# A change to a kernel

A Trainium2 kernel in Tile. Each change is traced through the code before it is run; then its result is given, and at the end why.

## The inputs

From the reference program:

~~~python
D_MODEL = 1024
BATCH = 1
SEQ = 1024
DEPTH = 1
D_A = 512
D_B = 512
N_HEADS = 8
HEAD_DIM = 64
D_C = N_HEADS * HEAD_DIM
CONV_WIDTH = 31
CHUNK = 128
N_GROUPS_B = 4
GROUP_DIM_B = D_B // N_GROUPS_B
Q_BLOCK = 128
N_BRANCHES = 3
EPS = 1e-6
SPLIT_SIZES = (N_BRANCHES * D_MODEL, 2 * D_A, D_A, 2 * D_B, D_B, D_C, D_C, D_C, D_C, N_HEADS)
N_IN = N_BRANCHES * D_MODEL + 3 * D_A + 3 * D_B + 4 * D_C + N_HEADS
kernel_name = "hybrid_gated_conformer_gmlp_fox"
_first_inputs = setup_inputs
_narrow_inputs = setup_inputs
~~~

The reference program's inputs, by name, type and shape:

~~~text
x: float32 [1, 1024, 1024]
norm_g: float32 [1, 1024]
w_in: float32 [1, 1024, 8200]
b_gate: float32 [1, 3072]
conv_w: float32 [1, 31, 512]
conv_b: float32 [1, 512]
conv_norm_g: float32 [1, 512]
conv_norm_b: float32 [1, 512]
w_a: float32 [1, 512, 1024]
gmlp_norm_g: float32 [1, 512]
w_s: float32 [1, 4, 128, 128]
b_s: float32 [1, 4, 128]
w_b: float32 [1, 512, 1024]
q_norm_g: float32 [1, 64]
k_norm_g: float32 [1, 64]
b_f: float32 [1, 8]
w_c: float32 [1, 512, 1024]
w_out: float32 [1, 1024, 1024]
~~~

## The kernel

This version passes the check below.

~~~python
from contextlib import ExitStack
import concourse.bass as bass
import concourse.tile as tile
from concourse import mybir
from concourse.masks import make_identity
from concourse._compat import with_exitstack
F32 = mybir.dt.float32
F32R = mybir.dt.float32r
AF = mybir.ActivationFunctionType
ALU = mybir.AluOpType
PSUM = bass.MemoryType.PSUM
DRAM = bass.MemoryType.DRAM
P = 128
EPS = 1e-6
BIG = 3.0e38
NEG = -1.0e30
LINE = 128
PRIO = 4000
PLAN = (3, 2, 6, 5, 4, 3)
GAPS = (5, 5, 5, 5, 5, 5, 5, 5, 6, 10)
WARM = 15
NPRE = sum(PLAN)
TENSOR = {mybir.EngineType.PE}
START = {mybir.EngineType.PE, mybir.EngineType.Activation, mybir.EngineType.DVE, mybir.EngineType.Pool}
@with_exitstack
def trunk_kernel(ctx, tc, x, norm_g, w_in, b_gate, conv_w, conv_b, conv_norm_g, conv_norm_b,
                 w_a, gmlp_norm_g, w_s, b_s, w_b, q_norm_g, k_norm_g, b_f, w_c, w_out, out):
    nc = tc.nc
    S, D = x.shape[1], x.shape[2]
    DA = conv_b.shape[1]
    DB = gmlp_norm_g.shape[1]
    HD = q_norm_g.shape[1]
    NH = b_f.shape[1]
    DC = NH * HD
    KW = conv_w.shape[1]
    NG = w_s.shape[1]
    NT = S // P
    KC = D // P
    JA, JB, JC = DA // P, DB // P, DC // P
    HALF = 512
    NHALF = S // HALF
    G0 = 0
    A0 = 3 * D
    AZ0 = A0 + 2 * DA
    BU0 = AZ0 + DA
    BV0 = BU0 + DB
    BZ0 = BV0 + DB
    Q0 = BZ0 + DB
    K0 = Q0 + DC
    V0 = K0 + DC
    CZ0 = V0 + DC
    F0 = CZ0 + DC
    x2, w2, out2 = x[0], w_in[0], out[0]
    def f32(ap):
        return ap.bitcast(F32)
    def pool(name, bufs=1, **kw):
        c = ExitStack()
        return c, c.enter_context(tc.tile_pool(name=name, bufs=bufs, **kw))
    const = ctx.enter_context(tc.tile_pool(name="const", bufs=1))
    edge = ctx.enter_context(tc.tile_pool(name="edge", bufs=1, side="right"))
    wpool = ctx.enter_context(tc.tile_pool(name="wpool", bufs=3))
    dram = ctx.enter_context(tc.tile_pool(name="dram", bufs=1, space=DRAM))
    mm_ctx, mm = pool("mm", bufs=2, space=PSUM)
    st_ctx, stp = pool("stp", bufs=1, space=PSUM)
    h_ctx, hpool = pool("hpool")
    h_hi = hpool.tile([P, KC, S], F32R, name="h_hi")
    h_lo = hpool.tile([P, KC, S], F32R, name="h_lo")
    hT = [[t[:, kc] for kc in range(KC)] for t in (h_hi, h_lo)]
    mix_ctx, mixp = pool("mixp")
    mixT = mixp.tile([P, JB, S], F32, name="mixT")
    vo_ctx, vo = pool("vo", bufs=JC, side="right")
    vp = [vo.tile([P, NT, P], F32, name=f"v{p}", tag="vo") for p in range(JC)]
    prep_ctx, prep = pool("prep")
    cv_ctx, cv = pool("cv")
    with tc.high_priority(offset=8 * PRIO):
        nc.scalar.preload_act_table_set("natural_log_exp_and_others")
    ident = const.tile([P, P], F32, name="ident")
    make_identity(nc, ident)
    mask = const.tile([P, P], F32, name="mask")
    nc.gpsimd.memset(mask, 0.0)
    nc.gpsimd.affine_select(out=mask, in_=mask, pattern=[[-1, P]], compare_op=ALU.is_ge,
                            fill=NEG, base=0, channel_multiplier=1)
    ones_ln = const.tile([P, P], F32R, name="ones_ln")
    nc.vector.memset(f32(ones_ln), 1.0 / DA)
    ones_hd = const.tile([P, P], F32R, name="ones_hd")
    nc.vector.memset(f32(ones_hd), 0.0)
    for j in range(P // HD):
        nc.vector.memset(f32(ones_hd[j * HD:(j + 1) * HD, j * HD:(j + 1) * HD]), 1.0 / HD)
    eps = edge.tile([P, 24], F32, name="eps")[:, 0:1]
    nc.vector.memset(eps, EPS)
    NVEC = 42
    vec = const.tile([P, 2 * LINE // 4], F32, name="vec")[:, 0:NVEC]
    cwT = const.tile([P, JA, LINE // 4], F32, name="cwT")[:, :, 0:KW]
    def newton(out_, ms, y0, y2, a, eng=None):
        if eng is None:
            nc.scalar.activation(y2, y0, AF.Square)
        else:
            eng.tensor_tensor(y2, y0, y0, op=ALU.mult)
        nc.vector.scalar_tensor_tensor(a, ms, EPS, y2, op0=ALU.add, op1=ALU.mult)
        nc.vector.tensor_scalar(a, a, -0.5, 1.5, op0=ALU.mult, op1=ALU.add)
        if out_ is not None:
            nc.vector.tensor_tensor(out_, y0, a, op=ALU.mult)
    def rsqrt(out_, ms, y0, y2, a):
        nc.scalar.activation(y0, ms, AF.Ln, bias=eps)
        nc.scalar.activation(y0, y0, AF.Exp, scale=-0.5)
        newton(out_, ms, y0, y2, a)
    KH = 4
    lo_eng = [nc.gpsimd]
    def slab(src, kchunks, c0):
        out_ = []
        v = src.rearrange("(kc p) n -> p kc n", p=P)
        with tc.high_priority(offset=2 * PRIO):
            for k0 in range(0, kchunks, KH):
                raw = wpool.tile([P, KH, P], F32, name="raw", bufs=2)
                nc.sync.dma_start(out=raw, in_=v[:, k0:k0 + KH, c0:c0 + P])
                hi = wpool.tile([P, KH, P], F32R, name="w_hi")
                lo = wpool.tile([P, KH, P], F32R, name="w_lo")
                nc.scalar.copy(hi, raw)
                lo_eng[0].tensor_tensor(lo, raw, f32(hi), op=ALU.subtract)
                out_.append((hi, lo))
        return out_
    def gemm_steps(w, act, evac):
        for hf in range(NHALF):
            ps = mm.tile([P, HALF], F32, name="ps", tag="mm")
            ts = slice(hf * HALF, (hf + 1) * HALF)
            for kc in range(len(w) * KH):
                wk, k = w[kc // KH], kc % KH
                for n, (a, b) in enumerate(((0, 0), (0, 1), (1, 0))):
                    nc.tensor.matmul(ps, lhsT=wk[a][:, k, :], rhs=act[b][kc][:, ts],
                                     start=kc == 0 and n == 0, stop=kc == len(w) * KH - 1 and n == 2)
                if kc == len(w) * KH - 1:
                    evac(hf, ps, ts)
                yield
    def gemm_T(w, act, evac):
        for _ in gemm_steps(w, act, evac):
            pass
    queue, later = [], []
    def fill(n):
        while n > 0 and queue:
            if next(queue[0], 0) == 0:
                queue.pop(0)
                continue
            n -= 1
            for item in list(later):
                item[0] -= 1
                if item[0] == 0:
                    later.remove(item)
                    item[1]()
    def qk_steps(c0, gcol, res):
        w = slab(w2, KC, c0)
        qn = prep.tile([P, S], F32, name="qn", bufs=2)
        res.append(qn)
        def evac(hf, ps, ts):
            raw = qn[:, ts]
            sq = prep.tile([P, HALF], F32, name="sq")
            hi = prep.tile([P, HALF], F32R, name="sqhi")
            lo = prep.tile([P, HALF], F32R, name="sqlo")
            nc.scalar.copy(raw, ps)
            nc.scalar.activation(hi, ps, AF.Square)
            nc.scalar.activation(sq, ps, AF.Square)
            nc.vector.tensor_tensor(lo, sq, f32(hi), op=ALU.subtract)
            def stat():
                y0 = prep.tile([P, HALF], F32, name="y0")
                s2 = prep.tile([P, HALF], F32, name="s2")
                st = stp.tile([P, HALF], F32, name="st", tag="st")
                nc.tensor.matmul(st, lhsT=ones_hd, rhs=hi, start=True, stop=False)
                nc.tensor.matmul(st, lhsT=ones_hd, rhs=lo, start=False, stop=True)
                rsqrt(None, st, y0, s2, s2)
                nc.gpsimd.tensor_tensor(raw, raw, y0, op=ALU.mult)
                nc.vector.scalar_tensor_tensor(raw, raw, vec[:, gcol:gcol + 1], s2,
                                               op0=ALU.mult, op1=ALU.mult)
            later.append([7, stat])
        yield from gemm_steps(w, hT, evac)
    PADC = KW - 1
    glu_d = [dram.tile([P, S], F32, name=f"glu_d{j}") for j in range(JA)]
    acc_d = [dram.tile([P, S], F32, name=f"acc_d{j}") for j in range(JA)]
    accn_d = [dram.tile([P, S], F32, name=f"accn_d{j}") for j in range(JA)]
    glu_done = []
    def glu_steps(j):
        sig = []
        def gate_half(hf, ps, ts):
            sig.append(prep.tile([P, HALF], F32, name="gst", bufs=2))
            ins = nc.scalar.activation(sig[hf], ps, AF.Sigmoid)
            if j == JA - 1 and hf == NHALF - 1:
                with tc.issue_after(ins.ins):
                    nc.scalar.preload_act_table_set("natural_log_exp_and_others")
        def value_half(hf, ps, ts):
            ins = nc.vector.tensor_tensor(sig[hf], ps, sig[hf], op=ALU.mult)
            nc.sync.dma_start(out=glu_d[j][:, ts], in_=sig[hf])
            if hf == NHALF - 1:
                glu_done.append(j)
            if glu_done:
                pace(ins, 6 * (hf + 1))
        yield from gemm_steps(slab(w2, KC, A0 + DA + j * P), hT, gate_half)
        yield from gemm_steps(slab(w2, KC, A0 + j * P), hT, value_half)
    def conv():
        for j in range(JA):
            assert j in glu_done
            for hf in range(NHALF):
                a_in = cv.tile([P, PADC + HALF], F32, name="a_in", bufs=2)
                acc = cv.tile([P, HALF], F32, name="acc")
                if hf == 0:
                    nc.gpsimd.memset(a_in[:, 0:PADC], 0.0)
                    nc.sync.dma_start(out=a_in[:, PADC:PADC + HALF], in_=glu_d[j][:, 0:HALF])
                else:
                    nc.sync.dma_start(out=a_in, in_=glu_d[j][:, hf * HALF - PADC:(hf + 1) * HALF])
                for k in range(KW):
                    if k == 0:
                        nc.vector.tensor_scalar(acc, a_in[:, 0:HALF], cwT[:, j, 0:1], vec[:, j:j + 1],
                                                op0=ALU.mult, op1=ALU.add)
                    else:
                        nc.vector.scalar_tensor_tensor(acc, a_in[:, k:k + HALF], cwT[:, j, k:k + 1], acc,
                                                       op0=ALU.mult, op1=ALU.add)
                    if k == KW - 1:
                        nc.sync.dma_start(out=acc_d[j][:, hf * HALF:(hf + 1) * HALF], in_=acc)
                    yield
    taps = conv()
    LATE = 2 * PRIO
    def pace(ins, n):
        for _ in range(n):
            with tc.issue_after(ins.ins), tc.high_priority(offset=-LATE):
                if next(taps, 0) == 0:
                    return
    wnat = w2.rearrange("(kc p) n -> p kc n", p=P)
    cT_d = dram.tile([NH, S], F32, name="cT_d")
    GATES = [(bi, d) for bi in (2, 1, 0) for d in range(KC) if (bi, d) != (0, 0)]
    gpre = {g: dram.tile([P, S], F32, name=f"gpre{n}") for n, g in enumerate(GATES[:NPRE])}
    def gate_pre(n):
        bi, d = GATES[n]
        def evac(hf, ps, ts):
            st = prep.tile([P, HALF], F32, name="gst", bufs=2)
            nc.scalar.copy(st, ps)
            nc.sync.dma_start(out=gpre[bi, d][:, ts], in_=st)
        yield from gemm_steps(slab(w2, KC, G0 + bi * D + d * P), hT, evac)
    with ExitStack() as ph:
        p0 = ph.enter_context(tc.tile_pool(name="p0", bufs=1))
        p0x = ph.enter_context(tc.tile_pool(name="p0x", bufs=2))
        ps0 = ph.enter_context(tc.tile_pool(name="ps0", bufs=3, space=PSUM))
        NV = DC + NH
        NVP = DC + LINE // 4
        N1 = DC // 2
        gb = p0.tile([P, D], F32, name="gb", tag="gbw")
        bfb = p0.tile([P, LINE // 4], F32, name="bfb")[:, 0:NH]
        fz = p0.tile([P, NT, NH], F32, name="fz")
        def load_x(i):
            xts.append(p0x.tile([P, D], F32, name="xt", bufs=4))
            nc.sync.dma_start(out=xts[i], in_=x2[i * P:(i + 1) * P, :])
        class Weights:
            def __init__(self, c0, n, f0=None):
                self.hi, self.lo, self.raw = [], [], []
                self.n = n if f0 is None else NV
                most = mixT.rearrange("p j s -> p (j s)")[:, 0:(KC - 1) * NV].rearrange("p (k n) -> p k n", n=NV)
                last = p0x.tile([P, NVP], F32, name="wv", bufs=1)
                if f0 is not None:
                    nc.sync.dma_start(out=most[:, :, n:NV], in_=wnat[:, 0:KC - 1, f0:f0 + NH])
                    nc.sync.dma_start(out=last[:, n:NV], in_=wnat[:, KC - 1, f0:f0 + NH])
                for kc in range(KC):
                    wv = most[:, kc] if kc < KC - 1 else last
                    nc.sync.dma_start(out=wv[:, 0:n], in_=wnat[:, kc, c0:c0 + n])
                    self.raw.append(wv[:, 0:self.n])
            def split(self, kc, eng):
                hi = p0x.tile([P, NVP], F32R, name="wv_hi", bufs=KC)[:, 0:self.n]
                lo = p0x.tile([P, NVP], F32R, name="wv_lo", bufs=KC)[:, 0:self.n]
                nc.scalar.copy(hi, self.raw[kc])
                eng.tensor_tensor(lo, self.raw[kc], f32(hi), op=ALU.subtract)
                self.hi.append(hi)
                self.lo.append(lo)
        xts = []
        junk = prep.tile([P, D], F32, name="junk", tag="qn", bufs=2)
        def norm(i, r, pieces):
            xt = xts[i]
            nc.scalar.activation(junk, xt, AF.Square, scale=float(D) ** -0.5, accum_out=r[:, 4:5])
            yield
            nc.scalar.activation(r[:, 0:1], r[:, 4:5], AF.Ln, bias=eps)
            yield
            nc.scalar.activation(r[:, 0:1], r[:, 0:1], AF.Exp, scale=-0.5)
            yield
            newton(r[:, 3:4], r[:, 4:5], r[:, 0:1], r[:, 1:2], r[:, 2:3], nc.vector)
            for c in range(0, D, D // pieces):
                cs = slice(c, c + D // pieces)
                nc.vector.scalar_tensor_tensor(xt[:, cs], xt[:, cs], r[:, 3:4], gb[:, cs], op0=ALU.mult, op1=ALU.mult)
            yield
        def trans(i):
            for j in range(KC // 4):
                tp = ps0.tile([P, 4, P], F32, name="tp")
                for k in range(4):
                    kc = j * 4 + k
                    nc.tensor.transpose(tp[:, k, :], xts[i][:, kc * P:(kc + 1) * P], ident)
                dst = (slice(None), slice(4 * j, 4 * j + 4), slice(i * P, (i + 1) * P))
                nc.scalar.copy(h_hi[dst], tp)
                nc.vector.tensor_tensor(h_lo[dst], tp, f32(h_hi[dst]), op=ALU.subtract)
                yield
        def prod(i, w, lag=0):
            pa = ps0.tile([P, HALF], F32, name="pa", bufs=2)
            pb = mm.tile([P, HALF], F32, name="pb", tag="mm")
            ts = slice(i * P, (i + 1) * P)
            done = 0
            for kc in range(KC):
                todo = [(kc, h_hi, w.hi), (kc, h_lo, w.hi)]
                todo += [(k, h_hi, w.lo) for k in range(max(kc - lag, 0), KC if kc == KC - 1 else kc - lag + 1)]
                for k, a, b in todo:
                    st, sp = done == 0, done == 3 * KC - 1
                    done += 1
                    nc.tensor.matmul(pa[:, 0:N1], lhsT=a[:, k, ts], rhs=b[k][:, 0:N1], start=st, stop=sp)
                    nc.tensor.matmul(pb[:, 0:NV - N1], lhsT=a[:, k, ts], rhs=b[k][:, N1:NV], start=st, stop=sp)
                if kc < KC - 1:
                    yield
            for p in range(JC):
                src = (pa, pb)[p // 2][:, (p % 2) * P:(p % 2 + 1) * P]
                (nc.scalar.copy if p % 2 else nc.vector.tensor_copy)(vp[p][:, i, :], src)
            nc.vector.tensor_tensor(fz[:, i, :], pb[:, N1:N1 + NH], bfb, op=ALU.add)
            yield
        def steps(*gens):
            for g in gens:
                next(g)
        def stat():
            return p0x.tile([P, 5], F32, name="r", bufs=NT)
        with tc.high_priority(offset=8 * PRIO), tc.manual_schedule(engines=START):
            wz = prep.tile([P, HALF], F32R, name="wz", tag="sqlo")
            nc.vector.memset(f32(wz), 0.0)
            wu = stp.tile([P, HALF], F32, name="wu", tag="st")
            load_x(0)
            nc.sync.dma_start(out=gb, in_=norm_g[0:1, :].broadcast_to([P, D]))
            load_x(1)
            wv = Weights(V0, DC, F0)
            nc.sync.dma_start(out=bfb, in_=b_f[0:1, :].broadcast_to([P, NH]))
            load_x(2)
            load_x(3)
            for _ in range(WARM):
                nc.tensor.matmul(wu, lhsT=wz[:, 0:P], rhs=wz, start=True, stop=True)
            ns = [norm(i, stat(), 4 if i == 0 else 2) for i in range(NT)]
            ts_ = [trans(i) for i in range(NT)]
            ps_ = [prod(i, wv, 2 if i == 0 else 0) for i in range(NT)]
            steps(ns[0], ns[0], ns[0], ns[1], ns[0])
            wv.split(0, nc.vector)
            steps(ns[1], ts_[0], ns[1], ts_[0])
            wv.split(1, nc.gpsimd)
            steps(ps_[0], ps_[0], ns[1])
            wv.split(2, nc.gpsimd)
            wv.split(3, nc.vector)
            steps(ps_[0], ps_[0])
            wv.split(4, nc.gpsimd)
            wv.split(5, nc.vector)
            steps(ps_[0])
            wv.split(6, nc.gpsimd)
            wv.split(7, nc.vector)
            steps(ts_[1], ts_[1], ns[2], ns[2], ns[2])
            steps(ps_[0], ps_[1], ps_[0], ps_[1], ns[2], ps_[0], ps_[1], ps_[1], ps_[1], ts_[2], ts_[2], ps_[1])
            for i in range(2, NT):
                if i + 2 < NT:
                    load_x(i + 2)
                if i + 1 < NT:
                    steps(ns[i + 1], ns[i + 1], ns[i + 1])
                steps(ps_[i - 1], ps_[i - 1])
                steps(*[ps_[i]] * 3)
                if i + 1 < NT:
                    steps(ns[i + 1], ps_[i], ps_[i], ts_[i + 1], ts_[i + 1], ps_[i])
                else:
                    steps(*[ps_[i]] * 5)
        order = tc.manual_schedule(engines=TENSOR)
        order.__enter__()
        qk0 = []
        queue += [glu_steps(j) for j in range(JA)]
        fill(2 * KC)
        rows = p0.tile([NVEC, P], F32, name="rows")
        nc.vector.memset(rows, 0.0)
        nc.sync.dma_start(out=rows[0:4], in_=conv_b[0].rearrange("(j p) -> j p", p=P))
        nc.sync.dma_start(out=rows[4:8], in_=conv_norm_g[0].rearrange("(j p) -> j p", p=P))
        nc.sync.dma_start(out=rows[8:12], in_=conv_norm_b[0].rearrange("(j p) -> j p", p=P))
        nc.sync.dma_start(out=rows[12:36], in_=b_gate[0].rearrange("(j p) -> j p", p=P))
        for j in range(2):
            nc.sync.dma_start(out=rows[36:37, j * HD:(j + 1) * HD], in_=q_norm_g[0:1, :])
            nc.sync.dma_start(out=rows[37:38, j * HD:(j + 1) * HD], in_=k_norm_g[0:1, :])
        nc.sync.dma_start(out=rows[38:42], in_=gmlp_norm_g[0].rearrange("(j p) -> j p", p=P))
        cw = p0x.tile([KW, DA], F32, name="cw", tag="wv", bufs=1)
        nc.sync.dma_start(out=cw, in_=conv_w[0])
        pv_ = ps0.tile([P, 4, P], F32, name="pv_", tag="tp")
        nc.tensor.transpose(pv_[:, 0, 0:NVEC], rows, ident[0:NVEC, 0:NVEC])
        nc.vector.tensor_copy(vec, pv_[:, 0, 0:NVEC])
        pc_ = ps0.tile([P, 4, P], F32, name="pc_", tag="tp")
        for j in range(JA):
            nc.tensor.transpose(pc_[:, j, 0:KW], cw[:, j * P:(j + 1) * P], ident[0:KW, 0:KW])
        nc.vector.tensor_copy(cwT, pc_[:, 0:JA, 0:KW])
        lt = [p0.tile([P, NT, NH], F32, name=f"lt{n}") for n in range(4)]
        nc.vector.scalar_tensor_tensor(lt[0], fz, -1.0, fz, op0=ALU.mult, op1=ALU.max)
        nc.scalar.activation(lt[0], lt[0], AF.Exp, scale=-1.0)
        nc.vector.tensor_scalar(lt[1], lt[0], 2.0, None, op0=ALU.add)
        nc.vector.reciprocal(lt[1], lt[1])
        nc.vector.tensor_tensor(lt[1], lt[0], lt[1], op=ALU.mult)
        nc.vector.tensor_tensor(lt[2], lt[1], lt[1], op=ALU.mult)
        nc.vector.tensor_scalar(lt[3], lt[2], 1.0 / 17, None, op0=ALU.mult)
        for n in (15, 13, 11, 9, 7, 5, 3):
            nc.vector.scalar_tensor_tensor(lt[3], lt[3], 1.0 / n, lt[2], op0=ALU.add, op1=ALU.mult)
        nc.vector.scalar_tensor_tensor(lt[3], lt[3], 1.0, lt[1], op0=ALU.add, op1=ALU.mult)
        nc.vector.tensor_scalar(lt[0], fz, 0.0, None, op0=ALU.min)
        nc.vector.scalar_tensor_tensor(lt[3], lt[3], -2.0, lt[0], op0=ALU.mult, op1=ALU.add)
        lfT = p0x.tile([NH, S], F32, name="lfT", tag="xt", bufs=4)
        zer = p0x.tile([NH, S], F32, name="zer", tag="xt", bufs=4)
        nc.gpsimd.memset(zer, 0.0)
        fill(KC)
        for q in range(2):
            pf = ps0.tile([P, 4, P], F32, name="pf", tag="tp")
            for k in range(4):
                nc.tensor.transpose(pf[0:NH, k, :], lt[3][:, 4 * q + k, :], ident)
            nc.vector.tensor_copy(lfT[:, q * HALF:(q + 1) * HALF], pf[0:NH].rearrange("p a b -> p (a b)"))
        cT = p0x.tile([NH, S], F32, name="cT", tag="xt", bufs=4)
        nc.vector.tensor_tensor_scan(out=cT, data0=lfT, data1=zer, initial=0.0, op0=ALU.add, op1=ALU.add)
        nc.vector.tensor_scalar(cT, cT, -float(HD) ** 0.5, None, op0=ALU.mult)
        nc.sync.dma_start(out=cT_d, in_=cT)
        bsb = p0.tile([P, NG, P], F32, name="bsb")
        wsT = p0.tile([P, NG, 2, P], F32R, name="wsT", tag="gbw")
        nc.sync.dma_start(out=bsb.rearrange("p g t -> p (g t)"),
                          in_=b_s[0].rearrange("g t -> (g t)")[None, :].broadcast_to([P, NG * P]))
        ws = p0x.tile([P, NG, P], F32, name="ws", tag="xt", bufs=4)
        nc.sync.dma_start(out=ws, in_=w_s[0].rearrange("g t s -> t g s"))
        nc.gpsimd.affine_select(out=ws, in_=ws, pattern=[[0, NG], [-1, P]], compare_op=ALU.is_ge,
                                fill=0.0, base=0, channel_multiplier=1)
        fill(KC)
        tw = ps0.tile([P, NG, P], F32, name="tw", tag="tp")
        for g in range(NG):
            nc.tensor.transpose(tw[:, g, :], ws[:, g, :], ident)
        nc.scalar.copy(wsT[:, :, 0, :], tw)
        nc.vector.tensor_tensor(wsT[:, :, 1, :], tw, f32(wsT[:, :, 0, :]), op=ALU.subtract)
        fill(1000)
        gates = iter(range(NPRE))
        queue += [qk_steps(Q0, 36, qk0), qk_steps(K0, 37, qk0)] + [gate_pre(next(gates)) for _ in range(PLAN[0])]
        wb = Weights(BV0, DB)
        for kc in range(KC):
            wb.split(kc, nc.vector if kc % 3 else nc.gpsimd)
        def mixing(i):
            ts = slice(i * P, (i + 1) * P)
            tv = ps0.tile([P, HALF], F32, name="tv", tag="pa", bufs=2)
            for kc in range(KC):
                for n, (a, b) in enumerate(((h_hi, wb.hi), (h_hi, wb.lo), (h_lo, wb.hi))):
                    nc.tensor.matmul(tv, lhsT=a[:, kc, ts], rhs=b[kc][:, 0:DB],
                                     start=kc == 0 and n == 0, stop=kc == KC - 1 and n == 2)
            r = p0x.tile([P, 5], F32, name="gr")
            nc.scalar.activation(mixT[:, :, ts], tv.rearrange("p (g t) -> p g t", g=NG), AF.Square,
                                 scale=float(DB) ** -0.5, accum_out=r[:, 4:5])
            rsqrt(r[:, 3:4], r[:, 4:5], r[:, 0:1], r[:, 1:2], r[:, 2:3])
            vg = p0x.tile([P, 2, DB], F32R, name="vg", tag="xt", bufs=4)
            nc.scalar.activation(vg[:, 0], tv, AF.Copy, scale=r[:, 3:4])
            ins = nc.vector.scalar_tensor_tensor(vg[:, 1], tv, r[:, 3:4], f32(vg[:, 0]), op0=ALU.mult,
                                                 op1=ALU.subtract)
            pace(ins, 3)
            yield
            for g0 in range(0, NG, 2):
                pm = ps0.tile([P, 2, 2, P], F32, name="pm", tag="tp")
                for gg in range(2):
                    g = g0 + gg
                    for z in range(2):
                        nc.tensor.matmul(pm[:, gg].rearrange("p a t -> p (a t)"), lhsT=vg[:, z, g * P:(g + 1) * P],
                                         rhs=wsT[:, g].rearrange("p a t -> p (a t)"), start=z == 0, stop=z == 1)
                for gg in range(2):
                    g = g0 + gg
                    dst, gain = mixT[:, g, ts], vec[:, 38 + g:39 + g]
                    nc.vector.scalar_tensor_tensor(dst, pm[:, gg, 1], gain, bsb[:, g], op0=ALU.mult, op1=ALU.add)
                    ins = nc.vector.scalar_tensor_tensor(dst, pm[:, gg, 0], gain, dst, op0=ALU.mult, op1=ALU.add)
            pace(ins, 3)
            yield
        ms = [mixing(i) for i in range(NT)]
        for i in range(NT):
            next(ms[i])
            fill(KC - 2)
            if i:
                next(ms[i - 1])
            fill(2)
        fill(6)
        next(ms[NT - 1])
    with ExitStack() as ph:
        stk = ph.enter_context(tc.tile_pool(name="stk", bufs=2))
        pp = ph.enter_context(tc.tile_pool(name="pp", bufs=3))
        g1 = ph.enter_context(tc.tile_pool(name="g1", bufs=1))
        ps_s = ph.enter_context(tc.tile_pool(name="ps_s", bufs=2, space=PSUM))
        ps_t = ph.enter_context(tc.tile_pool(name="ps_t", bufs=2, space=PSUM))
        ps_v = ph.enter_context(tc.tile_pool(name="ps_v", bufs=1, space=PSUM))
        NPHI, NPLO = 2, 2
        phis = [g1.tile([P, 5, P], F32R, name=f"phi{n}") for n in range(NPHI)]
        plos = [g1.tile([P, 5, P], F32R, name=f"plo{n}") for n in range(NPLO)]
        for t in phis + plos:
            nc.gpsimd.memset(f32(t[:, 0, :]), 0.0)
        kls = [g1.tile([P, S], F32R, name=f"kl{e}") for e in range(2)]
        for e, t in enumerate(kls):
            nc.gpsimd.memset(f32(t[(1 - e) * HD:(2 - e) * HD]), 0.0)
        turn = [0, 0]
        def stack(e, qn, kn):
            own = slice(e * HD, (e + 1) * HD)
            oth = slice((1 - e) * HD, (2 - e) * HD)
            kl = kls[e]
            ka = stk.tile([P, S], F32R, name="ka")
            qa = stk.tile([P, S], F32R, name="qa")
            nc.scalar.copy(ka[own], kn[own])
            nc.scalar.copy(ka[oth], kn[own])
            nc.vector.tensor_copy(qa[own], qn[own])
            for hf in range(NHALF):
                ts = slice(hf * HALF, (hf + 1) * HALF)
                nc.gpsimd.tensor_tensor(qa[oth, ts], qn[own, ts], f32(qa[own, ts]), op=ALU.subtract)
            for hf in range(NHALF):
                ts = slice(hf * HALF, (hf + 1) * HALF)
                nc.gpsimd.tensor_tensor(kl[own, ts], kn[own, ts], f32(ka[own, ts]), op=ALU.subtract)
            return qa, ka, kl, own
        def head_v(h):
            vc = stk.tile([P, NT, 2 * HD], F32R, name="vc")
            vsrc = vp[h // 2][:, :, (h % 2) * HD:(h % 2 + 1) * HD]
            nc.scalar.copy(vc[:, :, 0:HD], vsrc)
            nc.gpsimd.tensor_tensor(vc[:, :, HD:2 * HD], vsrc, f32(vc[:, :, 0:HD]), op=ALU.subtract)
            return vc
        prs, cbs, heads = {}, {}, {}
        def score(h, g, q):
            qa, ka, kl, _ = heads[h][0]
            t = 2 * g + q
            if t == NT - 1:
                cbs[h] = [pp.tile([P, HALF], F32, name=f"cb{n}", bufs=2 - n) for n in range(NHALF)]
                for n, cb in enumerate(cbs[h]):
                    nc.sync.dma_start(out=cb, in_=cT_d[h:h + 1, n * HALF:(n + 1) * HALF].broadcast_to([P, HALF]))
            kl_ = (t + 1) * P
            qs = slice(t * P, (t + 1) * P)
            pt = pp.tile([P, S if g % 2 else S - 2 * P], F32, name=f"pt{g % 2}", bufs=2)
            nm = pp.tile([P, 8], F32, name="nm", bufs=6)
            cb = cbs[h][kl_ > HALF]
            own = slice(t * P % HALF, t * P % HALF + P)
            nc.gpsimd.tensor_tensor(cb[:, own], cb[:, own], mask, op=ALU.add)
            spans = [(0, min(kl_, HALF))] + ([(HALF, kl_ - HALF)] if kl_ > HALF else [])
            for ci, (c0, n) in enumerate(spans):
                w = max(256, n)
                cs = slice(c0, c0 + w)
                s = ps_s.tile([P, HALF], F32, name="s")
                nc.tensor.matmul(s[:, 0:w], lhsT=qa[:, qs], rhs=ka[:, cs], start=True, stop=False)
                nc.tensor.matmul(s[:, 0:w], lhsT=qa[:, qs], rhs=kl[:, cs], start=False, stop=True)
                nc.vector.tensor_tensor_reduce(out=pt[:, c0:c0 + n], in0=s[:, 0:n], in1=cbs[h][ci][:, 0:n],
                                               scale=-float(HD) ** -0.5,
                                               scalar=nm[:, ci - 1:ci] if ci else BIG, op0=ALU.add,
                                               op1=ALU.min, accum_out=nm[:, ci:ci + 1])
            ci = len(spans) - 1
            nc.scalar.activation(pt[:, 0:kl_], pt[:, 0:kl_], AF.Exp, bias=nm[:, ci:ci + 1], scale=-1.0,
                                 accum_out=nm[:, 2:3])
            nc.vector.reciprocal(nm[:, 3:4], nm[:, 2:3])
            nc.gpsimd.tensor_scalar(pt[:, 0:kl_], pt[:, 0:kl_], nm[:, 3:4], 1.0, op0=ALU.mult, op1=ALU.mult)
            prs[h, g, q] = pt
        def turned(h, g, k2):
            blocks = [(2 * k2, 0), (2 * k2, 1)] + ([(2 * k2 + 1, 0)] if k2 < g else []) + [(2 * k2 + 1, 1)]
            n = len(blocks)
            tp = ps_t.tile([P, 4, P], F32, name="tpp")
            for b, (kb, q) in enumerate(blocks):
                nc.tensor.transpose(tp[:, b, :], prs[h, g, q][:, kb * P:(kb + 1) * P], ident)
            phi = phis[turn[0] % NPHI]
            plo = plos[turn[1] % NPLO]
            turn[0] += 1
            turn[1] += 1
            nc.scalar.copy(phi[:, 1:n + 1], tp[:, 0:n])
            ins = nc.vector.tensor_tensor(plo[:, 1:n + 1], tp[:, 0:n], f32(phi[:, 1:n + 1]), op=ALU.subtract)
            pace(ins, 2)
            return phi, plo
        def weigh(h, g, k2, parts):
            vc = heads[h][1]
            if k2 == 0:
                heads[h][3] = ps_v.tile([P, HALF], F32, name="o")
            o = heads[h][3]
            for kk in range(2):
                kb = 2 * k2 + kk
                src = slice(1, 3) if kk == 0 else slice(3, 5) if k2 < g else slice(0, 4, 3)
                for z, part in enumerate(parts):
                    nc.tensor.matmul(o[:, 0:2 * P], lhsT=vc[:, kb, :], rhs=part[:, src, :],
                                     start=kb == 0 and z == 0, stop=kb == 2 * g + 1 and z == 1)
            if k2 == g:
                own, oT = heads[h][0][3], heads[h][2]
                ob = pp.tile([HD, 2 * P], F32, name="ob", bufs=2)
                nc.scalar.copy(ob, o[HD:2 * HD, 0:2 * P])
                nc.vector.tensor_tensor(oT[own, 2 * g * P:(2 * g + 2) * P], o[0:HD, 0:2 * P], ob, op=ALU.add)
        def u_slab(j):
            yield from gemm_steps(slab(w2, KC, BU0 + j * P), hT, lambda hf, ps, ts: nc.vector.tensor_tensor(
                mixT[:, j, ts], ps, mixT[:, j, ts], op=ALU.mult))
        oTs = []
        qks = [qk0] + [[] for _ in range(JC - 1)]
        def ready(h):
            with tc.high_priority(offset=PRIO):
                if h % 2 == 0:
                    oTs.append(vo.tile([P, S], F32, name=f"oT{h // 2}", tag="vo"))
                heads[h] = [stack(h % 2, *qks[h // 2]), head_v(h), oTs[h // 2], None]
        def early(fn, *args):
            with tc.high_priority(offset=PRIO):
                return fn(*args)
        queue += [gate_pre(next(gates)) for _ in range(PLAN[1])]
        fill(7)
        ready(0)
        fill(14)
        early(score, 0, 3, 1)
        fill(4)
        early(score, 0, 3, 0)
        fill(9)
        for p in range(JC):
            if p < JC - 1:
                queue += [qk_steps(Q0 + (p + 1) * P, 36, qks[p + 1]), qk_steps(K0 + (p + 1) * P, 37, qks[p + 1])]
            queue += [gate_pre(next(gates)) for _ in range(PLAN[p + 2])]
        queue += [u_slab(j) for j in range(JB)]
        SCORES = {0: (2, 1), 1: (2, 0), 4: (1, 1), 5: (1, 0), 6: (0, 1), 7: (0, 0), 8: (3, 1), 9: (3, 0)}
        places = [(h, g, k2) for h in range(NH) for g in reversed(range(NT // 2)) for k2 in range(g + 1)]
        PH = len(places) // NH
        parts = {}
        for n in range(len(places) + 2):
            if n >= 2:
                early(weigh, *places[n - 2], parts.pop(n - 2))
            if n == len(places):
                fill(6)
                continue
            if n > len(places):
                continue
            parts[n] = early(turned, *places[n])
            h, at = places[n][0], n % PH
            first = GAPS[at] // 2 if at < PH - 1 else GAPS[at] // 4
            fill(first)
            if at in SCORES:
                g, q = SCORES[at]
                if g < NT // 2 - 1 or h + 1 < NH:
                    early(score, h if g < NT // 2 - 1 else h + 1, g, q)
            if (h % 2 or h == 0) and h + 1 < NH and at == 4:
                ready(h + 1)
            if h % 2 and h + 1 < NH and at == 9:
                ready(h + 2)
            fill(GAPS[at] - first)
        fill(1000)
    for _ in taps:
        pass
    cv_ctx.close()
    prep_ctx.close()
    st_ctx.close()
    mm_ctx.close()
    mm_ctx, mm = pool("mm6", bufs=6, space=PSUM)
    st_ctx, stp = pool("stp2", bufs=2, space=PSUM)
    lo_eng[0] = nc.vector
    NBR = 3 * JA
    br_ctx, br = pool("br", bufs=NBR, side="right")
    gp_ctx, gp = pool("gp", bufs=3, side="right")
    pt_ctx, ptp = pool("ptp", bufs=KC + 1 - JC, side="right")
    zp_ctx, zp = pool("zp", bufs=2, side="right")
    def gated(dst, j, c0, src):
        for b in dst:
            b.append(br.tile([P, S], F32R, name="br", tag="br"))
        def evac(hf, ps, ts):
            z = zp.tile([P, HALF], F32, name="z")
            a = src(hf, ts)
            nc.scalar.activation(z, ps, AF.Silu)
            nc.vector.tensor_tensor(a, a, z, op=ALU.mult)
            nc.scalar.copy(dst[0][j][:, ts], a)
            nc.vector.tensor_tensor(dst[1][j][:, ts], a, f32(dst[0][j][:, ts]), op=ALU.subtract)
        yield from gemm_steps(slab(w2, KC, c0 + j * P), hT, evac)
    part = []
    def gate(bi, d, dst):
        bias = vec[:, 12 + bi * KC + d:13 + bi * KC + d]
        if (bi, d) in gpre:
            for hf in range(NHALF):
                nc.sync.dma_start(out=dst[hf], in_=gpre[bi, d][:, hf * HALF:(hf + 1) * HALF])
                nc.scalar.activation(dst[hf], dst[hf], AF.Sigmoid, bias=bias)
        else:
            gemm_T(slab(w2, KC, G0 + bi * D + d * P), hT,
                   lambda hf, ps, ts: nc.scalar.activation(dst[hf], ps, AF.Sigmoid, bias=bias))
    def gate_tiles():
        return [gp.tile([P, HALF], F32, name="gt") for _ in range(NHALF)]
    def merge_steps(bi, d, b, wm, gt=None, after=None):
        if gt is None:
            gt = gate_tiles()
            gate(bi, d, gt)
        def evac(hf, ps, ts):
            if len(part) == d:
                part.append(vo.tile([P, S], F32, name=f"part{d}", tag="vo") if d < JC else
                            ptp.tile([P, S], F32, name=f"part{d}", tag="pt"))
            if bi == 2:
                nc.vector.tensor_tensor(part[d][:, ts], ps, gt[hf], op=ALU.mult)
            else:
                nc.vector.tensor_tensor(gt[hf], ps, gt[hf], op=ALU.mult)
                nc.vector.tensor_tensor(part[d][:, ts], part[d][:, ts], gt[hf], op=ALU.add)
            if after is not None:
                after(d, ts)
        yield from gemm_steps(slab(wm[0], len(b[0]), d * P), b, evac)
    cc, bb, ab = ([], []), ([], []), ([], [])
    queue += [gated(cc, j, CZ0, lambda hf, ts, j=j: oTs[j][:, ts]) for j in range(JC)]
    queue += [gated(bb, j, BZ0, lambda hf, ts, j=j: mixT[:, j, ts]) for j in range(2)]
    queue += [merge_steps(2, d, cc, w_c) for d in range(KC)]
    fill(6)
    with ExitStack() as ph:
        QT = 256
        n2 = ph.enter_context(tc.tile_pool(name="n2", bufs=1))
        def norm_steps(q):
            ts = slice(q * QT, (q + 1) * QT)
            acc = n2.tile([P, JA, QT], F32, name="acq", bufs=2)
            for j in range(JA):
                nc.sync.dma_start(out=acc[:, j], in_=acc_d[j][:, ts])
            for rnd in range(2):
                sm = n2.tile([P, QT], F32, name="nsum", bufs=2)
                if rnd == 0:
                    nc.gpsimd.tensor_tensor(sm, acc[:, 0], acc[:, 1], op=ALU.add)
                    for j in range(2, JA):
                        nc.gpsimd.tensor_tensor(sm, sm, acc[:, j], op=ALU.add)
                else:
                    nc.scalar.activation(sm, acc[:, 0], AF.Square)
                    for j in range(1, JA):
                        s2 = n2.tile([P, QT], F32, name="ns2")
                        nc.scalar.activation(s2, acc[:, j], AF.Square)
                        nc.vector.tensor_tensor(sm, sm, s2, op=ALU.add)
                hi = n2.tile([P, QT], F32R, name="nhi")
                lo = n2.tile([P, QT], F32R, name="nlo")
                nc.scalar.copy(hi, sm)
                nc.vector.tensor_tensor(lo, sm, f32(hi), op=ALU.subtract)
                yield
                st = stp.tile([P, HALF], F32, name="st2", tag="st")[:, 0:QT]
                nc.tensor.matmul(st, lhsT=ones_ln, rhs=hi, start=True, stop=False)
                nc.tensor.matmul(st, lhsT=ones_ln, rhs=lo, start=False, stop=True)
                if rnd == 0:
                    for j in range(JA):
                        nc.vector.tensor_tensor(acc[:, j], acc[:, j], st, op=ALU.subtract)
            y = [n2.tile([P, QT], F32, name=f"ny{n}") for n in range(2)]
            rsqrt(y[0], st, y[0], y[1], y[1])
            for j in range(JA):
                nc.vector.tensor_tensor(acc[:, j], acc[:, j], y[0], op=ALU.mult)
                nc.scalar.activation(acc[:, j], acc[:, j], AF.Silu,
                                     bias=vec[:, 8 + j:9 + j], scale=vec[:, 4 + j:5 + j])
                nc.sync.dma_start(out=accn_d[j][:, ts], in_=acc[:, j])
        for q in range(S // QT):
            for _ in norm_steps(q):
                fill(16)
    fill(1000)
    an_ctx, anp = pool("anp", bufs=3)
    def norm_half(j):
        def src(hf, ts):
            a = anp.tile([P, HALF], F32, name="an")
            nc.sync.dma_start(out=a, in_=accn_d[j][:, ts])
            return a
        return src
    queue += [gated(bb, j, BZ0, lambda hf, ts, j=j: mixT[:, j, ts]) for j in range(2, JB)]
    queue += [gated(ab, j, AZ0, norm_half(j)) for j in range(2)]
    queue += [merge_steps(1, d, bb, w_b) for d in range(KC)]
    queue += [gated(ab, j, AZ0, norm_half(j)) for j in range(2, JA)]
    fill(1000)
    last = gate_tiles()
    gate(0, 0, last)
    zp_ctx.close()
    an_ctx.close()
    mix_ctx.close()
    h_ctx.close()
    ow_ctx, ow = pool("ow")
    wo = w_out[0].rearrange("(kc p) n -> p kc n", p=P)
    wos = [[ow.tile([P, KC, HALF], F32R, name=f"wo_{n}{nh}") for n in ("hi", "lo")] for nh in range(D // HALF)]
    def load_wo(nh, kc):
        hi, lo = wos[nh]
        raw = ow.tile([P, HALF], F32, name="wo_raw", bufs=3)
        nc.sync.dma_start(out=raw, in_=wo[:, kc, nh * HALF:(nh + 1) * HALF])
        nc.scalar.copy(hi[:, kc], raw)
        nc.vector.tensor_tensor(lo[:, kc], raw, f32(hi[:, kc]), op=ALU.subtract)
    mh_ctx, mhp = pool("mhp", bufs=KC - 4)
    m_hi, m_lo = [], []
    def whole(d, ts):
        if len(m_hi) == d:
            m_hi.append(br.tile([P, S], F32R, name=f"mhi{d}", tag="br") if d < 4 else
                        mhp.tile([P, S], F32R, name=f"mhi{d}", tag="mh"))
            m_lo.append(vo.tile([P, S], F32R, name=f"mlo{d}", tag="vo") if 0 < d <= JC else
                        ptp.tile([P, S], F32R, name=f"mlo{d}", tag="pt"))
        nc.scalar.copy(m_hi[d][:, ts], part[d][:, ts])
        nc.vector.tensor_tensor(m_lo[d][:, ts], part[d][:, ts], f32(m_hi[d][:, ts]), op=ALU.subtract)
    for d in range(KC):
        queue.append(merge_steps(0, d, ab, w_a, last if d == 0 else None, whole))
        fill(1000)
        load_wo(0, d)
    for d in range(KC):
        load_wo(1, d)
    ox_ctx, ox = pool("ox", bufs=5)
    def out_tiles(todo):
        tiles = []
        for nh, i, c, cols in todo:
            xr = ox.tile([P, HALF], F32, name="xr")[:, 0:cols]
            n0 = nh * HALF + c
            nc.sync.dma_start(out=xr, in_=x2[i * P:(i + 1) * P, n0:n0 + cols])
            tiles.append((nh, i, c, cols, xr, mm.tile([P, HALF], F32, name="ops", tag="mm")[:, 0:cols]))
        def products(tl, kcs):
            nh, i, c, cols, xr, ps = tl
            hi, lo = wos[nh]
            ts = slice(i * P, (i + 1) * P)
            for kc in kcs:
                for n, (a, b) in enumerate(((m_hi, hi), (m_hi, lo), (m_lo, hi))):
                    nc.tensor.matmul(ps, lhsT=a[kc][:, ts], rhs=b[:, kc, c:c + cols],
                                     start=kc == 0 and n == 0, stop=kc == KC - 1 and n == 2)
        for tl in tiles:
            products(tl, range(KC - 1))
        for tl in tiles:
            products(tl, range(KC - 1, KC))
            nh, i, c, cols, xr, ps = tl
            nc.vector.tensor_tensor(xr, ps, xr, op=ALU.add)
            n0 = nh * HALF + c
            nc.sync.dma_start(out=out2[i * P:(i + 1) * P, n0:n0 + cols], in_=xr)
    todo = [(nh, i, 0, HALF) for nh in range(D // HALF) for i in range(NT)]
    out_tiles(todo[0:4])
    for tl in todo[4:-1]:
        out_tiles([tl])
    for c in range(0, HALF, HALF // 2):
        out_tiles([(D // HALF - 1, NT - 1, c, HALF // 2)])
    ox_ctx.close()
    mh_ctx.close()
    ow_ctx.close()
    pt_ctx.close()
    gp_ctx.close()
    br_ctx.close()
    vo_ctx.close()
    st_ctx.close()
    mm_ctx.close()
    order.__exit__(None, None, None)
_INS = ['x', 'norm_g', 'w_in', 'b_gate', 'conv_w', 'conv_b', 'conv_norm_g', 'conv_norm_b', 'w_a',
        'gmlp_norm_g', 'w_s', 'b_s', 'w_b', 'q_norm_g', 'k_norm_g', 'b_f', 'w_c', 'w_out']
_OUTS = [((1, 1024, 1024), 'float32')]
def kernel(**inputs):
    import numpy as _np
    import concourse.bacc as _bacc
    import concourse.tile as _tile
    from concourse import mybir as _mybir
    from concourse.bass_utils import run_bass_kernel_spmd as _run
    nc = _bacc.Bacc("TRN2", target_bir_lowering=False, num_devices=1)
    arrays, args = {}, []
    for name in _INS:
        a = _np.ascontiguousarray(inputs[name])
        arrays[f"in_{name}_dram"] = a
        args.append(nc.dram_tensor(f"in_{name}_dram", a.shape, _mybir.dt.from_np(a.dtype), kind="ExternalInput").ap())
    for i, (shape, dtype) in enumerate(_OUTS):
        dt = _mybir.dt.from_np(_np.dtype(dtype))
        args.append(nc.dram_tensor(f"out_{i}_dram", shape, dt, kind="ExternalOutput").ap())
    with _tile.TileContext(nc, schedule_with_timeline_sim=True) as tc:
        trunk_kernel(tc, *args)
    r = _run(nc, [arrays], core_ids=[0])
    got = tuple(r.results[0][f"out_{i}_dram"] for i in range(len(_OUTS)))
    return got[0]
~~~

## The check

Each version is built for the chip and then run in the instruction-level simulator with its race detector on. The run must end, and the outputs must be finite and agree with the reference within bounds. A version can fail by a data race, a semaphore race, a deadlock, NaN or inf, wrong values, a read of memory that it has not written, or a refusal by the build. The simulator fills memory that was never written with NaN and refuses most reads of bytes that still belong to an earlier tile. Tile gives a tile its slot at its first write; tiles of one tag take their slots in the order in which the code first writes them, while other ready work may be reordered; a deadlock over slots is found when the kernel is built. The race detector takes semaphore waits and drains, with what follows from them, as order. Queue order serves between TensorE's matmuls and transposes, except in the row-tile case below; on another engine it does not order a compute instruction's write after an earlier compute instruction's read, whatever the distance. It also counts as data races, when nothing orders them, two engines on one PSUM bank and 32-partition quadrant, reads included; two matmuls from different row tiles of one tiling mode into one bank and quadrant; and two Pool instructions in which different Q7 cores both read or both write the same 16 partitions, the cores being counted from each operand's start partition. A wait on an engine's compute instruction covers its earlier compute instructions. Most reads of SBUF or PSUM bytes last written under another tensor's name are refused, padding included.

## Change 1, to the kernel above

~~~diff
--- before.py
+++ after.py
@@ -258,13 +258,12 @@
                     wv = most[:, kc] if kc < KC - 1 else last
                     nc.sync.dma_start(out=wv[:, 0:n], in_=wnat[:, kc, c0:c0 + n])
                     self.raw.append(wv[:, 0:self.n])
-            def split(self, kc, eng):
-                hi = p0x.tile([P, NVP], F32R, name="wv_hi", bufs=KC)[:, 0:self.n]
-                lo = p0x.tile([P, NVP], F32R, name="wv_lo", bufs=KC)[:, 0:self.n]
-                nc.scalar.copy(hi, self.raw[kc])
-                eng.tensor_tensor(lo, self.raw[kc], f32(hi), op=ALU.subtract)
-                self.hi.append(hi)
-                self.lo.append(lo)
+            def high(self, kc):
+                self.hi.append(p0x.tile([P, NVP], F32R, name="wv_hi", bufs=KC)[:, 0:self.n])
+                nc.scalar.copy(self.hi[kc], self.raw[kc])
+            def low(self, kc, eng):
+                self.lo.append(p0x.tile([P, NVP], F32R, name="wv_lo", bufs=KC)[:, 0:self.n])
+                eng.tensor_tensor(self.lo[kc], self.raw[kc], f32(self.hi[kc]), op=ALU.subtract)
         xts = []
         junk = prep.tile([P, D], F32, name="junk", tag="qn", bufs=2)
         def norm(i, r, pieces):
@@ -320,32 +319,49 @@
             nc.vector.memset(f32(wz), 0.0)
             wu = stp.tile([P, HALF], F32, name="wu", tag="st")
             load_x(0)
-            nc.sync.dma_start(out=gb, in_=norm_g[0:1, :].broadcast_to([P, D]))
+            gr = p0.tile([1, D], F32, name="gr0")
+            nc.sync.dma_start(out=gr, in_=norm_g[0:1, :])
             load_x(1)
             wv = Weights(V0, DC, F0)
             nc.sync.dma_start(out=bfb, in_=b_f[0:1, :].broadcast_to([P, NH]))
             load_x(2)
             load_x(3)
-            for _ in range(WARM):
-                nc.tensor.matmul(wu, lhsT=wz[:, 0:P], rhs=wz, start=True, stop=True)
+            one = p0.tile([1, P], F32, name="one")
+            nc.vector.memset(one, 1.0)
+            def warm(n):
+                for _ in range(n):
+                    nc.tensor.matmul(wu, lhsT=wz[:, 0:P], rhs=wz, start=True, stop=True)
             ns = [norm(i, stat(), 4 if i == 0 else 2) for i in range(NT)]
+            warm(WARM // 3)
+            for c, copy in ((0, nc.vector.tensor_copy), (HALF, nc.scalar.copy)):
+                gp_ = ps0.tile([P, 4, P], F32, name="gp_", tag="tp").rearrange("p a b -> p (a b)")
+                nc.tensor.matmul(gp_, lhsT=one, rhs=gr[:, c:c + HALF], start=True, stop=True)
+                if c:
+                    steps(ns[0], ns[0], ns[0])
+                copy(gb[:, c:c + HALF], gp_)
+            warm(WARM // 5)
             ts_ = [trans(i) for i in range(NT)]
-            ps_ = [prod(i, wv, 2 if i == 0 else 0) for i in range(NT)]
-            steps(ns[0], ns[0], ns[0], ns[1], ns[0])
-            wv.split(0, nc.vector)
-            steps(ns[1], ts_[0], ns[1], ts_[0])
-            wv.split(1, nc.gpsimd)
-            steps(ps_[0], ps_[0], ns[1])
-            wv.split(2, nc.gpsimd)
-            wv.split(3, nc.vector)
-            steps(ps_[0], ps_[0])
-            wv.split(4, nc.gpsimd)
-            wv.split(5, nc.vector)
+            ps_ = [prod(i, wv, 3 if i < 2 else 0) for i in range(NT)]
+            steps(ns[1], ns[0], ns[1], ns[1], ns[1])
+            steps(ts_[0])
+            wv.high(0)
+            steps(ts_[0])
+            wv.low(0, nc.vector)
+            wv.high(1)
             steps(ps_[0])
-            wv.split(6, nc.gpsimd)
-            wv.split(7, nc.vector)
-            steps(ts_[1], ts_[1], ns[2], ns[2], ns[2])
-            steps(ps_[0], ps_[1], ps_[0], ps_[1], ns[2], ps_[0], ps_[1], ps_[1], ps_[1], ts_[2], ts_[2], ps_[1])
+            wv.high(2)
+            steps(ts_[1])
+            wv.low(1, nc.vector)
+            wv.high(3)
+            steps(ps_[0], ts_[1])
+            wv.low(2, nc.vector)
+            for k in range(4, KC):
+                wv.high(k)
+                wv.low(k - 1, nc.vector)
+                steps(ps_[0], ps_[1])
+            steps(ns[2], ns[2], ns[2], ps_[0], ps_[1])
+            wv.low(KC - 1, nc.vector)
+            steps(ns[2], ps_[0], ps_[1], ts_[2], ts_[2])
             for i in range(2, NT):
                 if i + 2 < NT:
                     load_x(i + 2)
@@ -426,7 +442,8 @@
         queue += [qk_steps(Q0, 36, qk0), qk_steps(K0, 37, qk0)] + [gate_pre(next(gates)) for _ in range(PLAN[0])]
         wb = Weights(BV0, DB)
         for kc in range(KC):
-            wb.split(kc, nc.vector if kc % 3 else nc.gpsimd)
+            wb.high(kc)
+            wb.low(kc, nc.vector if kc % 3 else nc.gpsimd)
         def mixing(i):
             ts = slice(i * P, (i + 1) * P)
             tv = ps0.tile([P, HALF], F32, name="tv", tag="pa", bufs=2)
~~~

### Trace

1. The diff, in order.
 - `Weights.split` becomes `high` (tag `wv_hi`, ACT copy) and `low` (tag `wv_lo`, subtract).
 - `gb` is no longer filled by a broadcast DMA. New p0 tiles are `gr0` [1,1024] F32 and `one` [1,128] F32; two K=1 matmuls go into `gp_` (tag `tp`, 3 banks), and two copies go into `gb`.
 - The 15 warm matmuls become 5 + 3.
 - `prod` lag becomes 3 for i<2, and the opening step order is rewritten. All first-pass `lo` work moves to VectorE.
 - `wb.split` becomes `high` + `low`.

2. Generator counts. `norm` has 4 stages. `ns[0]` takes 3 inside the copy loop and 1 after it. `ns[1]` takes 1+3. `ns[2]` takes 3+1, and the later loop starts at `ns[3]`. `trans` has 2 stages: `ts_[0]`, `ts_[1]` and `ts_[2]` each get 2. `prod` has 8: `ps_[0]` gets 1, 1, 4 (k=4..7), 1, 1 = 8. `ps_[1]` gets 4+1+1 = 6, and `steps(ps_[i - 1], ps_[i - 1])` at i=2 gives 8. No generator is exhausted or left short.

3. Does lag 3 cover every low product once? At kc=0, `range(0, -2)` is empty, and kc=2 is empty too. kc=3 gives k=0, kc=4 gives 1, kc=5 gives 2, kc=6 gives 3, and kc=7 gives `range(4, 8)`. That is 8 low products and 16 high ones, so `done` reaches 23 = 3*KC-1 on the last and `stop` falls there. `start` is on the first. The sum has the same terms as before.

4. Are the list entries present when indexed? `ps_[0]` kc=0 needs hi[0], which is written. kc=1 needs hi[1], and `high(1)` is earlier. In the loop at k=4, kc=2 needs hi[2]. At k=5, kc=3 needs hi[3] and lo[0]. At k=6, hi[4] and lo[1]; at k=7, hi[5] and lo[2]. Then kc=6 needs hi[6] and lo[3], which was made at k=4. kc=7 needs lo[4..7]; lo[4..6] come at k=5..7 and `wv.low(KC - 1, nc.vector)` comes just before. `ps_[1]` trails by two steps, so its needs are older. Appends run 0..7 for both lists, so `self.hi[kc]` and `self.lo[kc]` name the right tiles.

5. Are the activations ready? `ps_[0]` begins after both `ts_[0]` steps, so h columns 0:128 for kc 0..7 are written. `ps_[1]` begins at k=4, after `ts_[1]` twice. `ts_[2]` precedes `ps_[2]`. These are ordinary tile dependencies, and Tile makes the waits.

6. `gb` bytes. Both halves are written (0:512 by VectorE, 512:1024 by ScalarE), and the first reader is the fourth stage of `ns[0]`, in `steps(ns[1], ns[0], ...)`, after both copies. Could the `gbw` slot be taken by `wsT` first? `wsT` is first written much later, after all norms.

7. The new matmuls. `one` is memset over its full [1,128]; `gr` is filled over its full [1,1024] by DMA. lhsT [1,128] and rhs [1,512] are both F32, both start at partition 0 and both lie in SBUF; the output is 512 fp32, one bank, on 128 partitions. Each product is 1.0 times a gain, a sum of one term. Each `gp_` receives one matmul with `start=True`, so no stale PSUM is added. Row tiles: no second matmul enters the same bank until the slot is released by its copy, so a K=1 row tile meets a full-array transpose only after a wait.

8. PSUM slots. mm 2, stp 1, tp 3, pa 2 make 8 banks. The `tp` order is gp_0, gp_1, ts0 j0, ts0 j1, ts1 j0 and so on. The fourth needs gp_0 released by the VectorE copy, which stands earlier in the code. `pa` and `mm` hold `ps_[0]` and `ps_[1]`; `ps_[2]` needs `ps_[0]` evacuated, and its last step is before the loop. Groups of `ps_[0]` and `ps_[1]` interleave, but in separate banks; the Trainium skill's PSUM page says a start clears bits only in its own bank, so neither loses its partial sums.

9. Is there a cycle under `manual_schedule(engines=START)`? The four engines follow code order. Every awaited producer or slot release stands earlier: ACT's second `gb` copy follows x0's statistics, which need only DMAs; VectorE's first copy needs gp_0 on PE, which follows five warm matmuls needing only `wz`. The `xt` slots: four loads at first, and load 4 comes at i=2, after `trans(0)`. Every wait points backwards.

10. Second `Weights`: `high(kc)` then `low(kc, ...)` reproduces the old body, with the same engines, tags and widths. `wu` still has no reader, and its memset `wz` precedes it. Dropping GpSimd subtractions removes Pool accesses; VectorE takes SBUF operands from partition 0 in both inputs.

11. SBUF space, in bytes per partition, small tiles rounded to 32.
 - const 2816, edge 96, wpool 16384, hpool 65536, mixp 16384, vo 16384.
 - prep: qn 8192, five of 2048, gst 4096 = 22528.
 - cv: 2*2176 + 2048 = 6400.
 - p0: 4096+128+256+512+1024+2048 = 8064, plus 4096+512 = 12672.
 - p0x: xt 16384, wv 2176, wv_hi 17408, wv_lo 17408, r 256, gr 64 = 53696.
 - Sum 212896. Active 224 KiB less 16 KiB of descriptor scratch is 212992.
 It fits by 96 bytes. Coarser rounding of the ten tiny `r`/`gr` slots, or a further reservation, would overflow; neither is shown in the printed lines. On the stated figures the sum closes, narrowly.

12. Weighing. Order, counts, slots and values close. The riskiest new read is `gb` after the split copy, closed by `copy(gb[:, c:c + HALF], gp_)` standing before the fourth `ns[0]` stage. The remaining doubt is the SBUF total, where a refusal at build would come first. The forecast is that it passes, with that margin as the main reserve.

Verdict before the run: it passes the check (chance of passing: 75 in 100).

### Result

The version was refused by the build.

~~~text
ValueError: Not enough space for pool "p0x" with 52.4375 kb per partition, max_allocated=0 in MemoryType.SB. There was 52.375 kb per partition left
  Pool allocated at kernel.py:237
  line 841, in kernel: trunk_kernel(tc, *args)
~~~

## Trying a fix

The message names `p0x`: it asks for 52.4375 kb, or 53696 bytes per partition, which is step 11's sum for that pool. Only 52.375 kb, or 53632 bytes, is left, so 64 bytes are missing. The trace's other pools sum to 159200, which leaves 53792 of 212992; the allocator has 160 fewer, and the message does not say where they go. The change set this off in `p0`: `gr0` adds 4096 bytes and `one` adds 512, since a one-partition tile takes its row bytes on every partition. Before it, 58240 bytes would have been left. A repair must free at least 64 bytes. `one` is dead after the two gain matmuls, so it can borrow the idle 2048-byte `y0` slot of `prep`, as `wz` borrows `sqlo`. That frees 512 bytes and keeps the new load.

~~~diff
--- before.py
+++ after.py
@@ -327,5 +327,5 @@
             load_x(2)
             load_x(3)
-            one = p0.tile([1, P], F32, name="one")
+            one = prep.tile([1, P], F32, name="one", tag="y0")
             nc.vector.memset(one, 1.0)
             def warm(n):
~~~

`p0` shrinks by 512 bytes and `prep` does not grow, so 54144 bytes should remain for the 53696 of `p0x`, a spare of 448. The slot's next tile, `y0` in `stat`, is first written after the opening and waits only for the two earlier K=1 matmuls, so no cycle arises; it is fully written before it is read. The main risk is a fault in the rewritten opening that the build refusal hid. Chance of passing: 87 in 100.

The patched version passed the check.

The run confirms that 512 fewer bytes in `p0` let the build through and that the new opening passes the check; it was not run on a chip. It does not show who owns the missing 160 bytes. The patch cures the shortage and gives up no part of the change: `one` only shares a slot that is used later. By the message's figure 448 bytes are spare. `gr0`, the larger tile, still stands in `p0`.

## Why change 1 failed

The build places `p0x` in whatever the live SBUF pools leave, and refuses a pool that is larger; the message states this rule. The change adds nothing to `p0x` itself. What protected it before was the smaller `p0`, 8064 bytes instead of 12672: the same `p0x` then had 4544 bytes to spare.

On a chip. The build refuses this version, so no program exists and nothing reaches a chip.

The trace in hindsight. Step 11 went wrong. Its listed sizes recount correctly: 159200 bytes before `p0x`, and its own figure for `p0x` equals the message's. The false part is "It fits by 96 bytes", which treated 212992 as exact. The Trainium skill's page on SBUF gives the usable space only as about 208 KiB. By the message the room is 212832, if every earlier pool is counted rightly, and no printed line names the owner of the difference.

The code showed 4608 new bytes in `p0` and a spare smaller than any tile in that pool. The step even named a further reservation as the danger, and step 12 then forecast a pass at 75. With a limit known only approximately, 96 bytes could not support that.

In step 9, "which need only DMAs" is not exact: the `AF.Ln` of x0's statistics also reads `eps`, which `nc.vector.memset(eps, EPS)` writes. That memset stands earlier in the code, so the step's conclusion holds. The generator counts, the 24 terms of `prod`, the list entries and the PSUM banks agree with the code. No second fault showed when the patched version ran.

To carry over. When a change adds a tile with a new tag to an SBUF pool, even a one-row tile, charge its full row bytes on every partition for each of its `bufs` slots, and total all pools that are live together. A spare of about a hundred bytes against an approximate limit does not show that the pools fit; an existing slot that is idle at that point may be borrowed.
